# A change to a kernel

A Trainium2 kernel in raw Bass. Each change is traced through the code before it is run; then its result is given, and at the end why.

## The inputs

From the reference program:

~~~python
D_MODEL = 1024
BATCH = 1
SEQ = 512
DEPTH = 1
CHUNK = 64
D_MIX = D_MODEL
HEAD_DIM = 64
ATT_WIDTH = 3 * D_MIX // 8
ATT_HEADS = ATT_WIDTH // HEAD_DIM
ATT_PAST_CHUNKS = 8
ATT_BAND = (ATT_PAST_CHUNKS + 1) * CHUNK
REL_CLIP = 128
ML_WIDTH = 3 * D_MIX // 8
ML_HEADS = ML_WIDTH // HEAD_DIM
CONV_WIDTH = 4
GLA_WIDTH = D_MIX - ATT_WIDTH - ML_WIDTH
GLA_HEADS = 4
GLA_DV = GLA_WIDTH // GLA_HEADS
GLA_DK = GLA_DV // 2
GLA_KW = GLA_HEADS * GLA_DK
GLA_RANK = 16
GLA_TAU = 16.0
IN_SPLITS = (ATT_WIDTH, ATT_WIDTH, ATT_WIDTH, ATT_WIDTH,
             ML_WIDTH, ML_WIDTH, ML_WIDTH, ML_WIDTH, ML_HEADS, ML_HEADS, ML_WIDTH,
             GLA_KW, GLA_KW, GLA_WIDTH, GLA_RANK, GLA_WIDTH)
D_IN = sum(IN_SPLITS)
EPS = 1e-6
NEG = -1e30
DEPTH_2 = 2
MEM_LEN = 256
N_MIXERS = 3
N_MIX_HEADS = 12
MIX_WIDTH = N_MIX_HEADS * HEAD_DIM
N_MEM_HEADS = 4
MEM_WIDTH = N_MEM_HEADS * HEAD_DIM
OUT_WIDTH = MIX_WIDTH + MEM_WIDTH
Q_BLOCK = 128
MLA_Q_RANK = 256
MLA_KV_RANK = 128
def setup_inputs(seed=0):
    out = dict(first_inputs(seed))
    for name, value in second_inputs(seed + 1).items():
        if name != "x":
            out[name + "_2"] = value
    return out
def setup_inputs(seed=0):
    import zlib
    import numpy as np
    out = dict(_drawn_inputs(seed))
    spreads = {}
    factors = {'b_alpha': 3.353,
     'rel_bias': 8.0,
     'mem_norm_2': 8.0,
     'mem_q_gain_2': 8.0,
     'mem_k_gain_2': 8.0,
     'fox_q_gain_2': 3.997,
     'fox_k_gain_2': 4.813,
     'mla_qa_norm_2': 8.0,
     'mla_kva_norm_2': 5.508,
     'mla_q_gain_2': 8.0,
     'mla_k_gain_2': 8.0,
     'ffn_conv_b_2': 5.606}
    for name, (base, spread) in spreads.items():
        noise = np.random.default_rng([zlib.crc32(name.encode()), seed]).standard_normal(out[name].shape)
        drawn = base * np.exp(spread * noise) if base else spread * noise
        out[name] = jnp.asarray(drawn.astype(out[name].dtype))
    for name, factor in factors.items():
        out[name] = (out[name] * factor).astype(out[name].dtype)
    return out
~~~

## The kernel

This version passes the check below. Parts that the changes do not touch are left out, as marked.

~~~python
from contextlib import ExitStack
import numpy as np
import concourse.bass as bass
from concourse import mybir
F32 = mybir.dt.float32
F32R = mybir.dt.float32r
BF16 = mybir.dt.bfloat16
I32 = mybir.dt.int32
ALU = mybir.AluOpType
ACT = mybir.ActivationFunctionType
AX = mybir.AxisListType.X
P = 128
T = 512
D = 1024
# ... lines 15 to 18 left out
def plan_chunks():
    out = []
    def fm(key, name, l, kt, c0, cols):
        for c in range(c0, c0 + cols, P):
            out.append((key, name, l, 0, kt, c, P))
    def tm(key, name, l, c0, cols, step=384):
        for c in range(c0, c0 + cols, step):
            n = min(step, c0 + cols - c)
            for half in range(2):
                out.append((key, name, l, half * 512, 4, c, n))
    fm("memk", "w_mem_kv_2", None, 8, 0, 256)
# ... lines 30 to 46 stand in the diff
        for half in range(2):
            for ct in range(11):
                c = (11 * half + ct) * P
                fm("up", "ffn_w_up_2", l, 8, c, P)
                fm("up", "ffn_w_up_2", l, 8, FF + c, P)
            for m in range(8):
                out.append(("down", "ffn_w_down_2", l, half * 1408, 11, m * P, P))
    fm("ff", "fox_w_in_2", 0, 8, 2304, 128)
    fm("fm", "fox_w_in_2", 0, 8, 2316, 256)
    fm("fqk", "fox_w_in_2", 0, 8, 0, 1536)
    tm("fv", "fox_w_in_2", 0, 1536, 768)
    tail(0)
    fm("ql", "mla_w_in_2", 0, 8, 0, 256)
    fm("kvl", "mla_w_in_2", 0, 8, 256, 128)
# ... lines 61 to 68 left out
def _vecs():
    at = 0
# ... lines 71 to 82 left out
        self.eng, self.used, self.val = eng, False, 0
# ... lines 84 to 89 left out
    def op(self, eng, fn, deps):
        h = Handle(eng)
        flat = list(self.held[eng])
        self.held[eng] = []
        stack = list(deps)
        while stack:
            d = stack.pop()
            if d is None:
                continue
            if isinstance(d, (list, tuple)) and not (len(d) == 3 and d[0] == "dma"):
                stack.extend(d)
                continue
            if isinstance(d, Handle):
                d.used = True
            flat.append(d)
        if eng == "pool" and self.q[eng]:
            self.q[eng][-1][2].used = True
            flat.append(self.q[eng][-1][2])
        self.q[eng].append((fn, flat, h))
        self.end[eng] = h
        return h
# ... lines 111 to 130 left out
        for fn, deps, h in self.q[eng]:
# ... lines 132 to 145 left out
        self.t, self.free = t, []
    def take(self):
        f, self.free = self.free, None
        assert f is not None, "slot in use"
        return f
    def done(self, *hs):
        self.free = list(hs)
# ... lines 153 to 155 left out
    def take(self):
        s = self.s[self.i % len(self.s)]
        self.i += 1
        return s, s.take()
def build(nc, d, out):
# ... lines 161 to 165 left out
    def sbuf(name, shape, dt=F32, scope=None):
        return (scope or ctx).enter_context(nc.sbuf_tensor(name, shape, dt))
    sems = {e: sem("s_" + e) for e in Queues.ENG}
    def mm(o, lhsT, rhs, start, stop, *deps):
        XTRA[0] += lhsT.dtype == F32
        return q.op("pe", lambda e: e.matmul(o, lhsT, rhs, start=start, stop=stop), deps)
    def mmx(o, lhsT, rhs, start, stop, *deps):
        return q.op("pe", lambda e: e.matmul(o, lhsT, rhs, start=start, stop=stop, skip_group_check=True), deps)
    def tr(o, i, ident, *deps):
        return q.op("pe", lambda e: e.transpose(o, i, ident), deps)
    def act(o, i, f, *deps, bias=0.0, scale=1.0, acc=None):
        if acc is None:
            return q.op("act", lambda e: e.activation(o, i, f, bias=bias, scale=scale), deps)
        return q.op("act", lambda e: e.activation(o, i, f, bias=bias, scale=scale, accum_out=acc), deps)
    def acopy(o, i, *deps):
        return q.op("act", lambda e: e.copy(o, i), deps)
    def tt(o, a, b, op, *deps, eng="dve"):
        return q.op(eng, lambda e: e.tensor_tensor(o, a, b, op), deps)
    def ts(o, a, s1, s2, op0, op1, *deps, eng="dve"):
        if op1 is None:
            return q.op(eng, lambda e: e.tensor_scalar(o, a, s1, None, op0), deps)
        return q.op(eng, lambda e: e.tensor_scalar(o, a, s1, s2, op0, op1), deps)
    def stt(o, a, s, b, op0, op1, *deps, eng="dve"):
        return q.op(eng, lambda e: e.scalar_tensor_tensor(out=o, in0=a, scalar=s, in1=b, op0=op0, op1=op1), deps)
    def cp(o, i, *deps, eng="dve"):
        return q.op(eng, lambda e: e.tensor_copy(o, i), deps)
    def recip(o, i, *deps):
        return q.op("dve", lambda e: e.reciprocal(o, i), deps)
    def red(o, i, op, *deps, negate=None):
        return q.op("dve", lambda e: e.tensor_reduce(o, i, AX, op, negate=negate), deps)
# ... lines 196 to 201 left out
    def dma(o, i, s, *deps):
        n = dcount[id(s)] = dcount.get(id(s), 0) + 16
        q.op("sp", lambda e: e.dma_start(o, i).then_inc(s, 16), deps)
        return ("dma", s, n)
    def table(name):
        end = q.end.get("act")
        q.op("act", lambda e: e.preload_act_table_set(name), ())
        if end is not None:
            q.end["act"] = end
    MUL, ADD, SUB, MAX, MIN = ALU.mult, ALU.add, ALU.subtract, ALU.max, ALU.min
    banks = [Slot(ctx.enter_context(nc.psum_tensor(f"bank{i}", [P, 512], F32))) for i in range(8)]
    RA = Ring(banks[0:7])
    stat = banks[7]
    RS, RT, RO = Ring(banks[0:4]), Ring(banks[4:6]), Ring(banks[6:8])
    ident = sbuf("ident", [P, P])
    identb = sbuf("identb", [P, P], BF16)
    maskb = sbuf("maskb", [P, P], BF16)
    ones = sbuf("ones", [P, P])
# ... lines 220 to 222 left out
    small = sbuf("small", [P, 256])
# ... lines 224 to 226 left out
    RST, RHI, RLO = Ring(stage), Ring(whi), Ring(wlo)
    hhi = sbuf("hhi", [P, 8, T], F32R)
    hlo = sbuf("hlo", [P, 8, T], F32R)
    xT = sbuf("xT", [P, 8, T])
    tmp = Ring([Slot(sbuf(f"tmp{i}", [P, T])) for i in range(5)])
# ... lines 232 to 238 left out
    s_stage = [sem(f"s_w{i}") for i in range(3)]
    s_x, s_c, s_m, s_u = sem("s_x"), sem("s_c"), sem("s_m"), sem("s_u")
    s_out = [sem("s_out0"), sem("s_out1")]
    def col(name, i=0, n=P):
        a = VECS[name][0] + i
        return vc[0:n, a:a + 1]
# ... lines 245 to 250 stand in the diff
    l_vc = dma(vc[:], d["vecs"], s_c)
    l_fb = dma(fb[:], d["fox_b_f_2"].rearrange("a n -> n a"), s_c)
    l_c = l_fb
    offs, at = [], 0
    for (_, _, _, _, kt, _, n) in chunks:
        offs.append(at)
        at += P * kt * n
    class W:
        pass
    state = {"next": 0, "loaded": 0, "split": 0}
    staged, ready = {}, {}
    def load(i):
        _, _, _, _, kt, _, n = chunks[i]
        w = kt * n
        s, free = RST.take()
        k = (RST.i - 1) % 3
        src = d["wts"][offs[i]:offs[i] + P * w].rearrange("(p w) -> p w", p=P)
        staged[i] = (s, dma(s.t[:, 0:w], src, s_stage[k], free))
    def split(i):
        _, _, _, _, kt, _, n = chunks[i]
        w = kt * n
        s, l = staged.pop(i)
        hi, f1 = RHI.take()
        lo, f2 = RLO.take()
# ... lines 275 to 278 left out
        o.hi = hi.t[:, 0:w].rearrange("p (k n) -> p k n", k=kt)
        o.lo = lo.t[:, 0:w].rearrange("p (k n) -> p k n", k=kt)
        o.rdy = b
        o.done = lambda h: (hi.done(h), lo.done(h))
        ready[i] = o
    def ahead(i):
        while True:
            n = state["split"]
            if state["loaded"] < min(len(chunks), n + 3):
                load(state["loaded"])
                state["loaded"] += 1
            elif n < len(chunks) and n <= i + 2 and RHI.s[RHI.i % len(RHI.s)].free is not None:
                split(n)
                state["split"] += 1
            else:
                return
    def weights(key):
        i = state["next"]
        state["next"] += 1
        assert chunks[i][0] == key, (chunks[i], key)
        ahead(i)
        return ready.pop(i)
# ... lines 301 to 303 left out
    c0 = mset(ident[:], 0.0)
    c_id = sel(ident[:], [[-1, P]], ALU.not_equal, 1.0, 0, 1, c0)
# ... lines 306 to 309 left out
    c_1 = mset(ones[:], 1.0)
# ... lines 311 to 313 left out
    c_e = mset(epsc[:], EPS)
    C = [c_id, c_idb, c_mk, c_1, c4, c5, c_e]
    def mm3(o, lh, ll, rh, rl, start, stop, *deps):
        mm(o, lh, rh, start, False, *deps)
        mm(o, lh, rl, False, False)
# ... lines 319 to 331 stand in the diff
    early = []
    def fm_first(keys, xh, xl, kt, n, dep, ring=None):
        w2 = [weights(key) for key in keys]
        bs = [(ring or RA).take() for _ in w2]
        for k in range(kt):
            for w, (b, free) in zip(w2, bs):
                h = mm3(b.t[:, 0:n], w.hi[:, k, :], w.lo[:, k, :], xh[:, k, 0:n], xl[:, k, 0:n],
                        k == 0, k == kt - 1, w.rdy, free, at(dep, k))
# ... lines 340 to 356 stand in the diff
        flip[0] += 1
        return acopy(o, i, *deps) if flip[0] % 2 else cp(o, i, *deps)
    def split_bank(b, h, hi, lo, scale=None):
        n = hi.shape[-1]
        if scale is None:
            a = acopy(hi, b.t[:, 0:n], h)
            z = tt(lo, b.t[:, 0:n], hi.bitcast(F32), SUB, a)
        else:
            a = act(hi, b.t[:, 0:n], ACT.Identity, h, scale=scale)
            z = stt(lo, b.t[:, 0:n], scale, hi.bitcast(F32), MUL, SUB, a)
        b.done(z)
        return z
    def rstd_of(o, i, n, *deps):
        a = act(o, i, ACT.Ln, *deps, scale=1.0 / n, bias=epsc[0:i.shape[0], :])
        return act(o, o, ACT.Exp, a, scale=-0.5)
    def token_rms(src, tiles, at, *deps):
        t, free = tmp.take()
        t2, free2 = tmp.take()
        sc = small[:, at:at + 2 * tiles]
        last = None
        for c in range(tiles):
            for hf in range(2):
                last = act((t, t2)[hf].t[:], src[:, c, hf * 512:(hf + 1) * 512], ACT.Square, *deps, free, free2, last,
                           acc=sc[:, 2 * c + hf:2 * c + hf + 1])
        t.done(last)
        t2.done(last)
        a = tt(small[:, at + 16:at + 16 + tiles], small[:, at:at + 2 * tiles:2], small[:, at + 1:at + 2 * tiles:2], ADD, last)
        return rstd_of(small[:, at + 16:at + 16 + tiles], small[:, at + 16:at + 16 + tiles], D, a), at + 16
    def transpose_tokens(src, tiles, ready_, dst, kts=range(8)):
        r = []
# ... lines 387 to 393 stand in the diff
    r, at_ = token_rms(memt, 2, 160, l_mem, C)
    for c in range(2):
        r2 = ts(memt[:, c, :], memt[:, c, :], small[:, at_ + c:at_ + c + 1], None, MUL, None, r, l_c)
    mh = hhi[:].rearrange("p a b -> p (a b)")[:, 0:2048].rearrange("p (k n) -> p k n", k=8)
    ml = hlo[:].rearrange("p a b -> p (a b)")[:, 0:2048].rearrange("p (k n) -> p k n", k=8)
    mr = transpose_tokens(memt, 2, r2, lambda kt, b, h: split_bank(b, h, mh[:, kt, :], ml[:, kt, :], col("mem_norm", kt)))
    r, at_ = token_rms(xt, 4, 0, l_x, C)
    for c in range(4):
        xr2 = ts(yt[:, c, :], xt[:, c, :], small[:, at_ + c:at_ + c + 1], None, MUL, None, r)
    for m in range(2):
        b, h = fm_tile("memk", mh, ml, 8, 256, mr)
        t, free = tmp.take()
        a = act(t.t[:, 0:256], b.t[:, 0:256], ACT.Square, h, free)
        b2, free = RA.take()
        g = mm(b2.t[:, 0:256], blk[:], t.t[:, 0:256], True, True, a, free, C)
        t2, free = tmp.take()
# ... lines 410 to 428 left out
    def attention(name, heads, dst, post=None, side=None):
# ... lines 430 to 432 left out
        biased = any(h.bias for h in heads)
# ... lines 434 to 437 left out
        S, PR, PT, O = {}, {}, {}, {}
# ... lines 439 to 457 left out
        def soft(t):
# ... lines 459 to 462 left out
            if heads[h].bias:
                s_, f2 = st.take()
                ba, bh = heads[h].bias(i, n)
                z = q.op("dve", lambda e: e.tensor_tensor_reduce(s_.t[:, 0:n], b.t[:, 0:n], ba, 1.0, -3e38, ADD,
                                                                 MAX, m), (g, bh, f2))
                b.done(z)
                z = ts(m, m, -1.0, None, MUL, None, z)
                a = act(p_.t[:, 0:n], s_.t[:, 0:n], ACT.Exp, z, free, bias=m, acc=rs[:, h, i:i + 1])
                s_.done(a)
            else:
                z = red(m, b.t[:, 0:n], MAX, g, negate=True)
                a = act(p_.t[:, 0:n], b.t[:, 0:n], ACT.Exp, z, free, bias=m, acc=rs[:, h, i:i + 1])
                b.done(a)
            PR[t] = (p_, a, n)
        def turn(t):
            p_, a, n = PR.pop(t)
            b, free = RT.take()
            for j in range(n // P):
# ... lines 481 to 487 stand in the diff
            h, i = items[t]
            s_, z, n = PT.pop(t)
            if t % 8 == 0:
                O[t // 8] = RO.take()
            b, free = O[t // 8]
            o = b.t[:, ((h % 2) * 4 + i) * 64:((h % 2) * 4 + i) * 64 + 64]
            for j in range(n // P):
                va, vh = heads[h].v(j)
                g = mm(o, s_.t[:, j * P:(j + 1) * P], va, j == 0, j == n // P - 1, z, vh, free)
            s_.done(g)
            if t % 8 == 7:
                h0 = h - 1
                rr = rs[:, h0:h0 + 2, :]
                a = recip(rr, rr, g)
# ... lines 502 to 524 left out
    def sigmoid_den(o, i, *deps):
        a = act(o, i, ACT.Exp, *deps, scale=-1.0)
        return ts(o, o, 1.0, None, ADD, None, a)
    def log_sigmoid(o, i, rows, n, *deps):
        t, free = tmp.take()
        tt_ = t.t[0:rows, 0:n]
        a = act(tt_, i, ACT.Abs, *deps, free)
        a = act(tt_, tt_, ACT.Exp, a, scale=-1.0)
        a = act(tt_, tt_, ACT.Ln, a, bias=1.0)
        z = stt(o, i, 0.0, tt_, MIN, SUB, a)
        t.done(z)
        return z
    q.mark("att1 proj")
    s1 = ExitStack()
    aqT = sbuf("aqT", [P, 3, T], scope=s1)
# ... lines 540 to 546 stand in the diff
        src = d["rel_ext"][hh:hh + 1, 1:513]
        skew = bass.AP(tensor=src.tensor, offset=src.offset, ap=[[1, P], [1, 512]])
        l_u = dma(U[:, hh, :], skew, s_u, bar)
    u_ok = mset(U[0:64, :, 0:64], NEG, l_u)
    q_, k_ = [], []
    fm_first(("aq", "aq"), hhi, hlo, 8, T, hr)
    for m in range(3):
        b, h = fm_tile("aq", hhi, hlo, 8, T, hr)
        z = act(aqT[:, m, :], b.t[:], ACT.Identity, h, scale=0.125)
        b.done(z)
        q_.append(z)
    for m in range(3):
        b, h = fm_tile("ak", hhi, hlo, 8, T)
# ... lines 560 to 582 stand in the diff
        base = U[:, h, n - 1:n]
        return bass.AP(tensor=base.tensor, offset=base.offset, ap=[base.ap[0], [-1, n]]), u_ok
    q.mark("att1")
    def att_head(h):
# ... lines 587 to 594 stand in the diff
    q.barrier()
    sc.close()
    s1.close()
    q.mark("mlstm proj")
    s2 = ExitStack()
    cqk = sbuf("cqk", [P, 6, T], scope=s2)
    mva = sbuf("mva", [P, 4, 6, 65], scope=s2)
# ... lines 602 to 614 stand in the diff
    gml = sbuf("gml", [P, 384], scope=s2)
# ... lines 616 to 667 stand in the diff
    z = q.op("dve", lambda e: e.tensor_tensor_scan(Am[:], ones[0:6, 0:1].to_broadcast([6, T]), aj[:], 0.0, MUL, MAX), (z,))
# ... lines 669 to 674 stand in the diff
    for c in range(4):
        g = tr(b.t[:, 24 + c * 6:24 + c * 6 + 6], em[:, c * P:(c + 1) * P], ident[0:6, 0:6], z_e)
# ... lines 677 to 692 stand in the diff
    mden = sbuf("mden", [P, 6, 4], scope=s2)
    OFF = [0, 512, 896, 1152]
    HS = {}
    def ml_decay(h):
        ab, free = RT.take()
        ga_ = mm(ab.t[:], ident[0:6, h:h + 1].to_broadcast([6, P]), Am[:], True, True, z_A, free, C)
        s_, f2 = scs.take()
        lasts = []
        for J in range(4):
            n = T - J * P
            dt_, free = dts.take()
            a = act(dt_.t[:, 0:n], ab.t[:, J * P:T], ACT.Exp, ga_, c_ok, free, scale=-1.0, bias=acol[:, J, h:h + 1])
            pz = sel(dt_.t[:, 0:P], [[1, P]], ALU.is_ge, 0.0, 0, -1, a)
# ... lines 706 to 712 stand in the diff
        ab.done(a)
        HS[h] = (s_, lasts)
    def ml_out(h):
        s_, lasts = HS.pop(h)
        b, free = RO.take()
        for i in range(4):
            for J in range(i + 1):
                o = OFF[J] + (i - J) * P
                g = mm(b.t[:, i * 65:(i + 1) * 65], s_.t[:, o:o + P], mva[:, J, h, :], J == 0, J == i,
                       lasts[J], mv_[J], free)
        s_.done(g)
        ov = b.t[:, 0:260].rearrange("p (i n) -> p i n", i=4)
        a = act(mden[:, h, :].unsqueeze(2), ov[:, :, 64:65], ACT.Abs, g)
        z = tt(mden[:, h, :].unsqueeze(2), mden[:, h, :].unsqueeze(2), ecol[:, :, h:h + 1], MAX, a, c_ok)
        z = recip(mden[:, h, :], mden[:, h, :], z)
# ... lines 728 to 766 stand in the diff
    ggn = sbuf("ggn", [P, 256], scope=s3)
    hg = sbuf("hg", [P, 4, 4, 64], scope=s3)
    nref = sbuf("nref", [P, 3], scope=s3)
# ... lines 770 to 776 stand in the diff
    mk_ = []
    for li in range(7):
        s = 64 >> li
        nb = P // (2 * s)
        v4 = msk[:, li, :].rearrange("p (a b s) -> p a b s", a=nb, b=2)[:, :, 1, :]
        z = mset(v4, 1.0, z0)
# ... lines 783 to 805 stand in the diff
            LV[li] = (gk, gq, zk, zq, None, None)
            return
        t, free = tmp.take()
        (k2, f1), (q2, f2) = kl.take(), ql.take()
        if li < 7:
            s = 64 >> li
            nb = T // (2 * s)
            bv = bT[:].rearrange("p (a s) -> p a s", s=2 * s)
            tv = t.t[:].rearrange("p (a s) -> p a s", s=2 * s)
            z = tt(tv, bv, bv[:, :, s - 1:s].to_broadcast([P, nb, 2 * s]), SUB, zb, free)
            a = act(t.t[:], t.t[:], ACT.Abs, z)
            a = act(t.t[:], t.t[:], ACT.Exp, a, scale=-1.0)
            zk2 = tt(k2.t[:], gk[:], t.t[:], MUL, a, zk, f1)
            zq2 = tt(q2.t[:], gq[:], t.t[:], MUL, a, zq, f2, eng="pool")
        else:
            J = li - 8
            n = (3 - J) * P
            e_ = bT[:, J * P + 127:J * P + 128]
            zr = ts(nref[:, J:J + 1], e_, -1.0, None, MUL, None, zb)
            a1 = act(t.t[:, 0:P], bT[:, J * P:(J + 1) * P], ACT.Exp, zb, free, scale=-1.0, bias=e_)
            a2 = act(t.t[:, P:T - J * P], bT[:, (J + 1) * P:T], ACT.Exp, zr, bias=nref[:, J:J + 1])
            zk2 = tt(k2.t[:, 0:P], gk[:, J * P:(J + 1) * P], t.t[:, 0:P], MUL, a1, f1)
            zq2 = tt(q2.t[:, 0:n], gq[:, (J + 1) * P:T], t.t[:, P:T - J * P], MUL, a2, f2)
        t.done(zk2, zq2)
        LV[li] = (k2.t, q2.t, zk2, zq2, k2, q2)
    level(8)
    level(9)
    gv_ = []
    for c, (b, h) in enumerate(tm_group("gv", hhi, hlo, 4, 256)):
# ... lines 835 to 851 stand in the diff
    for at_i, li in enumerate(order):
        K_, Q_, zk2, zq2, k2, q2 = LV.pop(li)
        bs = []
        for h in range(4):
            b, free = RA.take()
            hp = slice(32 * h, 32 * h + 32)
            if li >= 8:
                n = (11 - li) * P
                g = mm(b.t[:, 0:n], K_[hp, 0:P], Q_[hp, 0:n], True, True, zk2, zq2, free)
            else:
                for c in range(4):
                    g = mm(b.t[:, c * P:(c + 1) * P], K_[hp, c * P:(c + 1) * P], Q_[hp, c * P:(c + 1) * P], True,
                           True, zk2, zq2, free)
            bs.append((b, g))
        if k2 is not None:
            k2.done(g)
            q2.done(g)
        if at_i + 2 < len(order):
            level(order[at_i + 2])
        for h, (b, g) in enumerate(bs):
            if li >= 8:
                z = evac(AX_[li - 8][:, h, :], b.t[:, 0:n], g)
                ax_[li - 8, h] = z
            else:
                mb = (msk[:, li, :] if li < 7 else ident[:]).bitcast(I32).unsqueeze(1).to_broadcast([P, 4, P])
                bv4 = b.t[:].rearrange("p (c n) -> p c n", c=4)
                z = q.op("dve", lambda e, h=h, mb=mb, bv4=bv4: e.copy_predicated(ATT[:, :, h, :], mb, bv4),
# ... lines 879 to 888 stand in the diff
            for J in range(i):
# ... lines 890 to 903 stand in the diff
    stats = {"pend": []}
    def stat_begin():
        stats["b"], stats["free"] = stat, stat.take()
        stats["n"] = 0
    def stat_add(k, dep):
        t, f2 = tmp.take()
        stats["pend"].append((t, act(t.t[:], xT[:, k, :], ACT.Square, dep, f2)))
    def stat_sum():
        for t, a in stats["pend"]:
            stats["g"] = mm(stat.t[:], ones[:], t.t[:], stats["n"] == 0, stats["n"] == 7, a, stats["free"])
            stats["n"] += 1
            t.done(stats["g"])
        stats["pend"] = []
    def fm_norm(gname, g0):
# ... lines 918 to 920 left out
        rb, f2 = hold.take()
        a = rstd_of(rb.t[:], stat.t[:], D, stats["g"], f2)
        stat.done(a)
        out_ = []
        for k in range(8):
            t, f2 = tmp.take()
            z0_ = stt(t.t[:], xT[:, k, :], col(gname, g0 + k), rb.t[:], MUL, MUL, a, f2, xlast["h"][k])
            a2 = acopy(hhi[:, k, :], t.t[:], z0_)
            z = tt(hlo[:, k, :], t.t[:], hhi[:, k, :].bitcast(F32), SUB, a2, eng="pool" if k % 2 else "dve")
            t.done(z)
            out_.append(z)
        rb.done(z0_)
        return out_
    q.mark("out1")
# ... lines 935 to 947 stand in the diff
            a = act(t.t[:, 0:n], xt[:, c, g0:g0 + n], ACT.Square, z, free, zs_, acc=sqs[:, c, gi:gi + 1])
            t.done(a)
            rs_.append(a)
# ... lines 951 to 958 stand in the diff
        b.done(z)
        stat_sum()
        stat_add(kt, z)
        xz.append(z)
        return z
    stat_begin()
    ahead(state["next"])
    transpose_tokens(xt, 4, r2, to_x)
# ... lines 967 to 970 left out
    mscope.close()
    def head_normed(key, dst, gcol, dep=None, gdep=None):
        b, h = fm_tile(key, hhi, hlo, 8, T, dep)
        t, free = tmp.take()
        a = act(t.t[:], b.t[:], ACT.Square, h, free)
        yield None
        b2, free = RA.take()
        g = mm(b2.t[:], blk[:], t.t[:], True, True, a, free)
        t.done(g)
        t2, free = tmp.take()
# ... lines 981 to 993 left out
        out_, before = [], None
# ... lines 995 to 1002 left out
    def turned_outputs(l, scope):
        yr = Ring([Slot(sbuf(f"y{l}_{i}", [P, 4, P], scope=scope)) for i in range(2)])
        res, used = [None] * 8, {}
        def dst(g):
            s_, free = yr.take()
            used[g] = s_
            return lambda i: s_.t[:, i, :].rearrange("p (h n) -> p h n", h=2), free
        def post(g0, z):
            kt = (g0 + 6) % 8
# ... lines 1012 to 1029 left out
    def ffn(l, final, extra=None):
# ... lines 1031 to 1049 left out
        def gate(ct, tg, zg, tv, zv):
# ... lines 1051 to 1054 left out
            a2 = acopy(ahi[:, ct, :], tg.t[:], z, dlast)
# ... lines 1056 to 1059 left out
        def put_out(m, z):
            b, free = RA.take()
            for c in range(4):
                g2 = tr(b.t[:, c * P:(c + 1) * P], xT[:, m, c * P:(c + 1) * P], ident[:], z, free)
# ... lines 1064 to 1070 left out
        for half_ in range(2):
            fin = []
            behind = None
            for ct in range(11):
# ... lines 1075 to 1078 left out
                tg, zg = conv(b, h, ch)
# ... lines 1080 to 1082 left out
                tv, zv = conv(b, h, 22 + ch)
# ... lines 1084 to 1169 left out
    yr, dst, post = turned_outputs(0, L0)
# ... lines 1171 to 1180 left out
        kk = sbuf("kk", [P, 4, 16], scope=fs)
# ... lines 1182 to 1225 left out
    zg = ts(gq96[:, 0:1], gq96[:, 0:1], 96 ** -0.5, None, MUL, None, l_q)
    def latent(tiles, key, n, gname, base, dep=None):
        bs = []
        b2, f2 = RO.take()
# ... lines 1230 to 1236 left out
        rb, free = hold.take()
# ... lines 1238 to 1240 left out
        for m in range(tiles):
# ... lines 1242 to 1244 left out
            a2 = acopy(lhi[:, base + m, :], t.t[:], z)
# ... lines 1246 to 1254 left out
    b, free = RA.take()
# ... lines 1256 to 1258 left out
    t, free = tmp.take()
    z = cp(t.t[0:32, :], b.t[0:32, :], g, free)
    b.done(z)
    b, free = RA.take()
# ... lines 1263 to 1274 left out
        return tt(x2, t4[2], t4[3], ADD, z3_, z4_, z5_, eng=eng)
# ... lines 1276 to 1279 left out
    GR = {}
    def mla_group(j, ring):
# ... lines 1282 to 1286 left out
        def begin():
            s_ = grp[j % 2]
# ... lines 1289 to 1336 left out
        def scale(x, rr):
# ... lines 1338 to 1359 left out
    def mla_start(h):
# ... lines 1361 to 1363 left out
        s_, nz = GR[h // 4][0:2]
        outs = []
        for src, ring, gi in ((s_.t[0], qh_r, 0), (s_.t[1], kh_r, 1)):
# ... lines 1367 to 1369 left out
            o_, f2 = ring.take()
# ... lines 1371 to 1379 left out
    yr, dst, post = turned_outputs(1, L1)
# ... lines 1381 to 1402 left out
        def _(e):
            q.emit("pool", e, sems)
        @block.tensor
        def _(e):
            q.emit("pe", e, sems)
# ... lines 1408 to 1413 stand in the diff
        parts.append(w[k0:k0 + kt * P, c0:c0 + n].reshape(kt, P, n).transpose(1, 0, 2).reshape(-1))
    vec = np.zeros((P, NVEC), np.float32)
    def put(name, m):
        c, n = VECS[name]
        vec[:, c:c + n] = m
    put("norm_g", a["norm_g"][0].reshape(8, P).T)
    put("conv_w", a["conv_w"][0].reshape(4, 6, P).transpose(2, 1, 0).reshape(P, 24))
# ... lines 1421 to 1425 left out
    put("b_alpha", a["b_alpha"].reshape(1, P).T)
    put("fq", np.tile(a["fox_q_gain_2"][0], 2)[:, None])
# ... lines 1428 to 1451 left out
~~~

## The check

Each version is built for the chip and then run in the instruction-level simulator with its race detector on. The run must end, and the outputs must be finite and agree with the reference within bounds. A version can fail by a data race, a semaphore race, a deadlock, NaN or inf, wrong values, a read of memory that it has not written, or a refusal by the build. The simulator fills memory that was never written with NaN and refuses most reads of bytes that still belong to an earlier tile.

## Change 1, to the kernel above

~~~diff
--- before.py
+++ after.py
@@ -30,17 +30,16 @@
     tm("memv", "w_mem_kv_2", None, 256, 256)
     fm("aq", "w_in", 0, 8, 0, 384)
     fm("ak", "w_in", 0, 8, 384, 384)
+    tm("ag", "w_in", 0, 1152, 384)
     tm("av", "w_in", 0, 768, 384)
-    tm("ag", "w_in", 0, 1152, 384)
+    out.append(("gate", "gates", None, 0, 8, 0, 48))
+    tm("mo", "w_in", 0, 2688, 384)
     fm("mqk", "w_in", 0, 8, 1536, 768)
+    tm("mg", "w_in", 0, 3084, 384)
     tm("mv", "w_in", 0, 2304, 384)
-    tm("mo", "w_in", 0, 2688, 384)
-    fm("gate", "w_in", 0, 8, 3072, 128)
-    tm("mg", "w_in", 0, 3084, 384)
-    fm("ga", "w_in", 0, 8, 3980, 128)
+    tm("gg", "w_in", 0, 3996, 256)
     fm("gqk", "w_in", 0, 8, 3468, 256)
     tm("gv", "w_in", 0, 3724, 256)
-    tm("gg", "w_in", 0, 3996, 256)
     tm("wo1", "w_out", 0, 0, 1024)
     def tail(l):
         fm("wo", "w_out_2", l, 8, 0, 1024)
@@ -245,6 +244,7 @@
     mscope = ExitStack()
     xt = sbuf("xt", [P, 4, D], scope=mscope)
     yt = xT[:].rearrange("p a b -> p (a b)").rearrange("p (c n) -> p c n", c=4)
+    bT = sbuf("bT", [P, T], scope=mscope)
     iscope = ExitStack()
     memt = sbuf("memt", [P, 2, D], scope=iscope)
     l_mem = dma(memt[:], d["mem_2"].rearrange("a (c p) n -> p (a c) n", p=P), s_m)
@@ -319,13 +319,13 @@
         return mm(o, ll, rh, False, stop)
     def at(dep, k):
         return dep[k] if isinstance(dep, list) else dep
-    def fm_tile(key, xh, xl, kt, n, dep=None, ring=None):
+    def fm_tile(key, xh, xl, kt, n, dep=None, ring=None, rows=P):
         if early:
             return early.pop(0)
         w = weights(key)
         b, free = (ring or RA).take()
         for k in range(kt):
-            h = mm3(b.t[:, 0:n], w.hi[:, k, :], w.lo[:, k, :], xh[:, k, 0:n], xl[:, k, 0:n],
+            h = mm3(b.t[0:rows, 0:n], w.hi[:, k, :], w.lo[:, k, :], xh[:, k, 0:n], xl[:, k, 0:n],
                     k == 0, k == kt - 1, w.rdy, free, at(dep, k))
         w.done(h)
         return b, h
@@ -340,17 +340,24 @@
                 if k == kt - 1:
                     w.done(h)
                     early.append((b, h))
-    def tm_group(key, xh, xl, tiles, cols, dep=None):
-        w2 = [weights(key), weights(key)]
+    def tm_group(key, xh, xl, tiles, cols, dep=None, mid=None):
+        w, bs = weights(key), []
         for c in range(tiles):
             b, free = RA.take()
-            for kk in range(8):
-                w = w2[kk // 4]
-                g = mm3(b.t[:, 0:cols], xh[:, kk, c * P:(c + 1) * P], xl[:, kk, c * P:(c + 1) * P],
-                        w.hi[:, kk % 4, :], w.lo[:, kk % 4, :], kk == 0, kk == 7, w.rdy, free, at(dep, kk))
+            bs.append(b)
+            for k in range(4):
+                g = mm3(b.t[:, 0:cols], xh[:, k, c * P:(c + 1) * P], xl[:, k, c * P:(c + 1) * P],
+                        w.hi[:, k, :], w.lo[:, k, :], k == 0, False, w.rdy, free, at(dep, k))
+        w.done(g)
+        if mid:
+            mid()
+        w = weights(key)
+        for c, b in enumerate(bs):
+            for k in range(4):
+                g = mm3(b.t[:, 0:cols], xh[:, k + 4, c * P:(c + 1) * P], xl[:, k + 4, c * P:(c + 1) * P],
+                        w.hi[:, k, :], w.lo[:, k, :], False, k == 3, w.rdy, at(dep, k + 4))
             if c == tiles - 1:
-                w2[0].done(g)
-                w2[1].done(g)
+                w.done(g)
             yield b, g
     flip = [0]
     def evac(o, i, *deps):
@@ -387,7 +394,7 @@
         for kt in kts:
             b, free = RA.take()
             for c in range(tiles):
-                h = tr(b.t[:, c * P:(c + 1) * P], src[:, c, kt * P:(kt + 1) * P], ident[:], ready_, free, C)
+                h = tr(b.t[:, c * P:(c + 1) * P], src[:, c, kt * P:(kt + 1) * P], ident[:], at(ready_, kt), free, C)
             r.append(dst(kt, b, h))
         return r
     q.mark("mem kv")
@@ -481,7 +488,7 @@
                 g = tr(b.t[:, j * P:(j + 1) * P], p_.t[:, j * P:(j + 1) * P], ident[:], a, free)
             p_.done(g)
             s_, f2 = pt.take()
-            z = cp(s_.t[:, 0:n], b.t[:, 0:n], g, f2)
+            z = (acopy if biased else cp)(s_.t[:, 0:n], b.t[:, 0:n], g, f2)
             b.done(z)
             PT[t] = (s_, z, n)
         def pv(t):
@@ -540,7 +547,6 @@
     akT = sbuf("akT", [P, 3, T], scope=s1)
     av = sbuf("av", [P, 4, 384], scope=s1)
     ag = sbuf("ag", [P, 4, 384], scope=s1)
-    ge = sbuf("ge", [P, 4, 384], scope=s1)
     U = sbuf("U", [P, 6, 512], scope=s1)
     bar = q.last()
     for hh in range(6):
@@ -560,23 +566,18 @@
         z = cp(akT[:, m, :], b.t[:], h)
         b.done(z)
         k_.append(z)
+    table("silu_and_others")
+    g_ok = []
+    for c, (b, h) in enumerate(tm_group("ag", hhi, hlo, 4, 384)):
+        a = act(ag[:, c, :], b.t[:, 0:384], ACT.Silu, h)
+        b.done(a)
+        g_ok.append(a)
+    table("natural_log_exp_and_others")
     v_ = []
     for c, (b, h) in enumerate(tm_group("av", hhi, hlo, 4, 384)):
         z = evac(av[:, c, :], b.t[:, 0:384], h)
         b.done(z)
         v_.append(z)
-    for c, (b, h) in enumerate(tm_group("ag", hhi, hlo, 4, 384)):
-        a = act(ge[:, c, :], b.t[:, 0:384], ACT.Exp, h, scale=-1.0)
-        z = cp(ag[:, c, :], b.t[:, 0:384], a)
-        b.done(z)
-    ag_last = [a, z]
-    def gate_part(c):
-        def go():
-            z = ts(ge[:, c], ge[:, c], 1.0, None, ADD, None, ag_last, eng="pool")
-            z = recip(ge[:, c], ge[:, c], z)
-            g_ok.append(tt(ag[:, c], ag[:, c], ge[:, c], MUL, z, eng="pool"))
-        return go
-    g_ok = []
     def half(h):
         return slice(64 * (h % 2), 64 * (h % 2) + 64)
     def u_bias(h, i, n):
@@ -587,8 +588,7 @@
         return Head(lambda i: (aqT[half(h), h // 2, i * P:(i + 1) * P], q_[h // 2]),
                     lambda n: (akT[half(h), h // 2, 0:n], k_[h // 2]),
                     lambda j: (av[:, j, h * 64:(h + 1) * 64], v_[j]),
-                    lambda i: P * (i + 1), bias=lambda i, n: u_bias(h, i, n),
-                    prep=gate_part(h - 1) if 1 <= h <= 4 else None)
+                    lambda i: P * (i + 1), bias=lambda i, n: u_bias(h, i, n))
     sc, fin = attention("att", [att_head(h) for h in range(6)],
                         lambda g: (lambda i: yt[:, i, g * P:(g + 1) * P].rearrange("p (h n) -> p h n", h=2), None))
     ya = tt(yt[:, :, 0:384], yt[:, :, 0:384], ag[:], MUL, fin, g_ok)
@@ -602,13 +602,14 @@
     mo = sbuf("mo", [P, 4, 384], scope=s2)
     mg = sbuf("mg", [P, 4, 384], scope=s2)
     hm = sbuf("hm", [P, 4, 6, 64], scope=s2)
-    gts = sbuf("gts", [12, T], scope=s2)
+    gts = sbuf("gts", [48, T], scope=s2)
+    wal = sbuf("wal", [48, P], scope=s2)
     fr = sbuf("fr", [6, T], scope=s2)
     lf = fr
     FF_ = sbuf("Fsum", [6, T], scope=s2)
     aj = sbuf("aj", [6, T], scope=s2)
     Am = sbuf("Am", [6, T], scope=s2)
-    em = sbuf("em", [6, T], scope=s2)
+    em = FF_
     bg = sbuf("bg", [12, 1], scope=s2)
     acol = sbuf("acol", [P, 4, 6], scope=s2)
     ecol = sbuf("ecol", [P, 4, 6], scope=s2)
@@ -616,52 +617,33 @@
     bar = q.last()
     l_g = dma(bg[:], d["b_gates"].rearrange("a n -> n a"), s_u, bar)
     l_g = dma(gml[:], d["ml_norm_g"][0:1, :].to_broadcast([P, 384]), s_u, bar)
+    l_g = dma(wal[32:48, :], d["w_alpha"].rearrange("a r n -> (a r) n"), s_u, bar)
     o6 = c_1
     onesv = mset(mva[:, :, :, 64:65], 1.0)
-    cq_, late = [], []
-    for m in range(6):
-        b, h = fm_tile("mqk", hhi, hlo, 8, T)
+    b, h = fm_tile("gate", hhi, hlo, 8, T, rows=48)
+    a = act(gts[0:12, :], b.t[0:12, :], ACT.Identity, h, l_g, bias=bg[:, 0:1])
+    a_ga = acopy(gts[32:48, :], b.t[32:48, :], h)
+    b.done(a_ga)
+    mo_ = []
+    def gate_rows():
+        b, free = RA.take()
+        g = mm(b.t[0:6, :], ident[0:12, 6:12], gts[0:12, :], True, True, a, free, C)
+        b2, free = RA.take()
+        g2 = mm(b2.t[:], wal[32:48, :], gts[32:48, :], True, True, a_ga, free, l_g)
+        z = acopy(fr[:], b.t[0:6, :], g)
+        b.done(z)
         t, free = tmp.take()
-        x_ = t.t
-        a = act(x_[:], b.t[:], ACT.Identity, h, free, l_c, scale=col("conv_w", 4 * m + 3))
-        z = a
-        for s in range(1, 4):
-            z = stt(x_[:, s:T], b.t[:, 0:T - s], col("conv_w", 4 * m + 3 - s), x_[:, s:T], MUL, ADD, z)
-        b.done(z)
-        t2, free = tmp.take()
-        a = act(t2.t[:], x_[:], ACT.Exp, z, free, scale=-1.0)
-        z = ts(t2.t[:], t2.t[:], 1.0, None, ADD, None, a, eng="pool")
-        def finish(m=m, x_=x_, t=t, t2=t2, z=z):
-            z = recip(t2.t[:], t2.t[:], z)
-            if m < 3:
-                z = tt(cqk[:, m, :], x_[:], t2.t[:], MUL, z, eng="pool")
-            else:
-                z = stt(cqk[:, m, :], x_[:], 0.125, t2.t[:], MUL, MUL, z)
-            t.done(z)
-            t2.done(z)
-            cq_.append(z)
-        if late:
-            late.pop()()
-        late.append(finish)
-    late.pop()()
-    mv_ = []
-    for c, (b, h) in enumerate(tm_group("mv", hhi, hlo, 4, 384)):
-        z = evac(mva[:, c, :, 0:64], b.t[:, 0:384].rearrange("p (h n) -> p h n", h=6), h, onesv)
-        b.done(z)
-        mv_.append(z)
-    mo_ = []
-    for c, (b, h) in enumerate(tm_group("mo", hhi, hlo, 4, 384)):
-        z = sigmoid_den(mo[:, c, :], b.t[:, 0:384], h)
-        b.done(z)
-        mo_.append(z)
-    b, h = fm_tile("gate", hhi, hlo, 8, T)
-    a = act(gts[:], b.t[0:12, :], ACT.Identity, h, l_g, bias=bg[:, 0:1])
-    b.done(a)
-    b, free = RA.take()
-    g = mm(b.t[0:6, :], ident[0:12, 6:12], gts[:], True, True, a, free, C)
-    a = acopy(fr[:], b.t[0:6, :], g)
-    b.done(a)
-    z = log_sigmoid(lf[:], fr[:], 6, T, a)
+        z2 = act(t.t[:], b2.t[:], ACT.Identity, g2, free, l_c, bias=col("b_alpha"))
+        b2.done(z2)
+        pend.extend([z, t, z2])
+    pend = []
+    for c, (b, h) in enumerate(tm_group("mo", hhi, hlo, 4, 384, mid=gate_rows)):
+        a = act(mo[:, c, :], b.t[:, 0:384], ACT.Exp, h, scale=-1.0)
+        b.done(a)
+        mo_.append(ts(mo[:, c, :], mo[:, c, :], 1.0, None, ADD, None, a, eng="pool"))
+    z, t_al, z2 = pend
+    al_ = t_al.t[:]
+    z = log_sigmoid(lf[:], fr[:], 6, T, z)
     z = q.op("dve", lambda e: e.tensor_tensor_scan(FF_[:], ones[0:6, 0:1].to_broadcast([6, T]), lf[:], 0.0, MUL, ADD), (z, o6))
     z = tt(aj[:], gts[0:6, :], FF_[:], SUB, z)
     z_a = z
@@ -669,6 +651,29 @@
     z_A = z
     z = tt(em[:], FF_[:], Am[:], ADD, z)
     z_e = act(em[:], em[:], ACT.Exp, z, scale=-1.0)
+    z = log_sigmoid(al_, al_, P, T, z2)
+    z = ts(al_, al_, 1.0 / 16.0, None, MUL, None, z)
+    zb = q.op("dve", lambda e: e.tensor_tensor_scan(bT[:], ones[:, 0:1].to_broadcast([P, T]), al_, 0.0, MUL,
+                                                    ADD), (z, c_1))
+    t_al.done(zb)
+    table("silu_and_others")
+    cq_ = []
+    for m in range(6):
+        b, h = fm_tile("mqk", hhi, hlo, 8, T)
+        t, free = tmp.take()
+        x_ = t.t
+        z = act(x_[:], b.t[:], ACT.Identity, h, free, l_c, scale=col("conv_w", 4 * m + 3))
+        for s in range(1, 4):
+            z = stt(x_[:, s:T], b.t[:, 0:T - s], col("conv_w", 4 * m + 3 - s), x_[:, s:T], MUL, ADD, z)
+        b.done(z)
+        a = act(cqk[:, m, :], x_[:], ACT.Silu, z)
+        t.done(a)
+        cq_.append(a)
+    mg_ = []
+    for c, (b, h) in enumerate(tm_group("mg", hhi, hlo, 4, 384)):
+        a = act(mg[:, c, :], b.t[:, 0:384], ACT.Silu, h)
+        b.done(a)
+        mg_.append(tt(mg[:, c, :], mg[:, c, :], gml[:], MUL, a, l_g, eng="pool"))
     b, free = RA.take()
     for c in range(4):
         tr(b.t[:, c * 6:c * 6 + 6], aj[:, c * P:(c + 1) * P], ident[0:6, 0:6], z_a, free)
@@ -677,16 +682,12 @@
     z = cp(acol[:].rearrange("p a b -> p (a b)"), b.t[:, 0:24], g)
     c_ok = cp(ecol[:].rearrange("p a b -> p (a b)"), b.t[:, 24:48], g)
     b.done(c_ok)
-    mg_ = []
-    for c, (b, h) in enumerate(tm_group("mg", hhi, hlo, 4, 384)):
-        t, free = tmp.take()
-        z = sigmoid_den(t.t[:, 0:384], b.t[:, 0:384], h, free)
-        z = tt(mo[:, c, :], mo[:, c, :], t.t[:, 0:384], MUL, z, mo_[c])
-        t.done(z)
-        z = recip(mo[:, c, :], mo[:, c, :], z)
-        z = tt(mg[:, c, :], b.t[:, 0:384], mo[:, c, :], MUL, z)
+    table("natural_log_exp_and_others")
+    mv_ = []
+    for c, (b, h) in enumerate(tm_group("mv", hhi, hlo, 4, 384)):
+        z = evac(mva[:, c, :, 0:64], b.t[:, 0:384].rearrange("p (h n) -> p h n", h=6), h, onesv)
         b.done(z)
-        mg_.append(z)
+        mv_.append(z)
     q.mark("mlstm core")
     dts = Ring([Slot(sbuf(f"dt{i}", [P, T], scope=s2)) for i in range(3)])
     scs = Ring([Slot(sbuf(f"scm{i}", [P, 1280], scope=s2)) for i in range(2)])
@@ -706,7 +707,7 @@
             b, free = RS.take()
             g = mm(b.t[:, 0:n], cqk[half(h), 3 + h // 2, J * P:(J + 1) * P], cqk[half(h), h // 2, J * P:T],
                    True, True, cq_[h // 2], cq_[3 + h // 2], free)
-            z = tt(s_.t[:, OFF[J]:OFF[J] + n], b.t[:, 0:n], dt_.t[:, 0:n], MUL, g, pz, a, f2)
+            z = stt(s_.t[:, OFF[J]:OFF[J] + n], b.t[:, 0:n], 0.125, dt_.t[:, 0:n], MUL, MUL, g, pz, a, f2)
             b.done(z)
             dt_.done(z)
             lasts.append(z)
@@ -728,39 +729,46 @@
         z = tt(hm[:, :, h, :], ov[:, :, 0:64], mden[:, h, :].unsqueeze(2).to_broadcast([P, 4, 64]), MUL, z)
         b.done(z)
         return z
-    ml_ok = []
-    for h in range(7):
+    ml_ok, nrm, ym = [], {}, [ya]
+    def ml_norm(h):
+        x_ = hm[:, :, h, :]
+        r = small[:, 32 + 4 * h:36 + 4 * h]
+        t, free = tmp.take()
+        tv = t.t[:, 0:256].rearrange("p (i n) -> p i n", i=4)
+        a = act(tv, x_, ACT.Square, ml_ok[h], free)
+        mh_ = mo[:, :, h * 64:(h + 1) * 64]
+        zr = recip(mh_, mh_, mo_)
+        gh_ = mg[:, :, h * 64:(h + 1) * 64]
+        zg = tt(gh_, gh_, mh_, MUL, zr, mg_, eng="pool")
+        z = red(r, tv, ADD, a)
+        t.done(z)
+        nrm[h] = (rstd_of(r, r, 64, z), zg)
+    def ml_last(h):
+        x_ = hm[:, :, h, :]
+        a, zg = nrm[h]
+        z = tt(x_, x_, small[:, 32 + 4 * h:36 + 4 * h].unsqueeze(2).to_broadcast([P, 4, 64]), MUL, a)
+        ym.append(tt(yt[:, :, 384 + h * 64:448 + h * 64], x_, mg[:, :, h * 64:(h + 1) * 64], MUL, z, zg))
+    for h in range(9):
         if h < 6:
             ml_decay(h)
-        if h > 0:
+        if 1 <= h <= 6:
             ml_ok.append(ml_out(h - 1))
-    def head_norm(hv, sq, rows, groups, n, *deps):
-        a = act(sq, hv, ACT.Square, *deps)
-        z = red(rows, sq, ADD, a)
-        return rstd_of(rows, rows, n, z)
-    hv = hm[:].rearrange("p i h n -> p (i h) n")
-    sq = mo[:].rearrange("p i (h n) -> p (i h) n", h=6)
-    a = head_norm(hv, sq, small[:, 32:56], 24, 64, ml_ok, mg_)
-    z = tt(hv, hv, small[:, 32:56].unsqueeze(2).to_broadcast([P, 24, 64]), MUL, a)
-    gb = gml[:].unsqueeze(1).to_broadcast([P, 4, 384])
-    hf_ = hm[:].rearrange("p i h n -> p i (h n)")
-    z2 = tt(mg[:], mg[:], gb, MUL, mg_, l_g)
-    ym = [tt(yt[:, :, 384:768], hf_, mg[:], MUL, z, z2), ya]
+        if h == 6:
+            ahead(state["next"])
+        if 2 <= h <= 7:
+            ml_norm(h - 2)
+        if h >= 3:
+            ml_last(h - 3)
     q.barrier()
     s2.close()
     def turn_y(y, kts, *deps):
-        return transpose_tokens(y, 4, deps, lambda kt, b, h: split_bank(b, h, hhi[:, kt, :], hlo[:, kt, :]), kts)
+        return transpose_tokens(y, 4, tuple(deps), lambda kt, b, h: split_bank(b, h, hhi[:, kt, :], hlo[:, kt, :]), kts)
     q.mark("gla")
     s3 = ExitStack()
     gq = sbuf("gq", [P, T], scope=s3)
     gk = sbuf("gk", [P, T], scope=s3)
     gv = sbuf("gv", [P, 4, 256], scope=s3)
     gg = sbuf("gg", [P, 4, 256], scope=s3)
-    ge2 = sbuf("ge2", [P, 4, 256], scope=s3)
-    gaT = sbuf("gaT", [16, T], scope=s3)
-    wal = sbuf("wal", [16, P], scope=s3)
-    pre = sbuf("pre", [P, T], scope=s3)
-    bT = sbuf("bT", [P, T], scope=s3)
     ATT = sbuf("ATT", [P, 4, 4, P], scope=s3)
     AX_ = [sbuf(f"AX{J}", [P, 4, (3 - J) * P], scope=s3) for J in range(3)]
     msk = sbuf("msk", [P, 7, P], scope=s3)
@@ -770,7 +778,6 @@
     kl = Ring([Slot(sbuf(f"kl{i}", [P, T], scope=s3)) for i in range(2)])
     ql = Ring([Slot(sbuf(f"ql{i}", [P, T], scope=s3)) for i in range(2)])
     bar = q.last()
-    l_a = dma(wal[:], d["w_alpha"].rearrange("a r n -> (a r) n"), s_u, bar)
     l_a = dma(ggn[:], d["gla_norm_g"][0:1, :].to_broadcast([P, 256]), s_u, bar)
     z0 = mset(msk[:], 0.0)
     z1 = mset(ATT[:], 0.0)
@@ -783,23 +790,19 @@
         z = sel(v4, [[-2 * s, nb], [0, s]], ALU.is_ge, 0.0, 0, 1, z)
         z = sel(v4, [[2 * s, nb], [0, s]], ALU.is_ge, 0.0, s - 1, -1, z)
         mk_.append(z)
-    b, h = fm_tile("ga", hhi, hlo, 8, T)
-    a = acopy(gaT[:], b.t[0:16, :], h)
-    b.done(a)
+    table("silu_and_others")
+    gg_ok = []
+    for c, (b, h) in enumerate(tm_group("gg", hhi, hlo, 4, 256)):
+        a = act(gg[:, c, :], b.t[:, 0:256], ACT.Silu, h)
+        b.done(a)
+        gg_ok.append(tt(gg[:, c, :], gg[:, c, :], ggn[:], MUL, a, l_a, eng="pool"))
+    table("natural_log_exp_and_others")
     b, h = fm_tile("gqk", hhi, hlo, 8, T)
     zq = act(gq[:], b.t[:], ACT.Identity, h, scale=32 ** -0.5)
     b.done(zq)
-    b, free = RA.take()
-    g = mm(b.t[:], wal[:], gaT[:], True, True, a, free, l_a)
-    a = act(pre[:], b.t[:], ACT.Identity, g, l_c, bias=col("b_alpha"))
-    b.done(a)
     b, h = fm_tile("gqk", hhi, hlo, 8, T)
     zk = cp(gk[:], b.t[:], h)
     b.done(zk)
-    z = log_sigmoid(pre[:], pre[:], P, T, a)
-    z = ts(pre[:], pre[:], 1.0 / 16.0, None, MUL, None, z)
-    zb = q.op("dve", lambda e: e.tensor_tensor_scan(bT[:], ones[:, 0:1].to_broadcast([P, T]), pre[:], 0.0, MUL,
-                                                    ADD), (z, c_1))
     LV = {}
     def level(li):
         if li == 7:
@@ -835,17 +838,7 @@
         z = evac(gv[:, c, :], b.t[:, 0:256], h)
         b.done(z)
         gv_.append(z)
-    for c, (b, h) in enumerate(tm_group("gg", hhi, hlo, 4, 256)):
-        a = act(ge2[:, c, :], b.t[:, 0:256], ACT.Exp, h, scale=-1.0)
-        z = cp(gg[:, c, :], b.t[:, 0:256], a)
-        b.done(z)
-    gg_last = [a, z]
     yr = turn_y(yt, range(0, 6), ym)
-    def gg_gate():
-        z = ts(ge2[:], ge2[:], 1.0, None, ADD, None, gg_last, eng="pool")
-        z = recip(ge2[:], ge2[:], z)
-        z = tt(gg[:], gg[:], ge2[:], MUL, z, eng="pool")
-        return tt(gg[:], gg[:], ggn[:].unsqueeze(1).to_broadcast([P, 4, 256]), MUL, z, l_a, eng="pool")
     ax_ = {}
     prev = {h: z1 for h in range(4)}
     order = [8, 9, 10, 0, 1, 2, 3, 4, 5, 6, 7]
@@ -879,10 +872,12 @@
                          (g, mk_[li] if li < 7 else None, prev[h]))
                 prev[h] = z
             b.done(z)
-        if at_i == 4:
-            gg_ok = gg_gate()
-    gz = []
-    for i in range(4):
+    ahead(state["next"])
+    gn, yz = {}, []
+    def gla_last(i):
+        z = tt(hg[:, i], hg[:, i], small[:, 64 + 4 * i:68 + 4 * i].unsqueeze(2).to_broadcast([P, 4, 64]), MUL, gn[i])
+        yz.append(tt(yt[:, i, 768:1024], hg[:, i].rearrange("p h n -> p (h n)"), gg[:, i, :], MUL, z, gg_ok))
+    for at_i, i in enumerate((3, 2, 1, 0)):
         b, free = RA.take()
         for h in range(4):
             o = b.t[:, h * 64:(h + 1) * 64]
@@ -890,14 +885,17 @@
                 mm(o, AX_[J][:, h, (i - J - 1) * P:(i - J) * P], gv[:, J, h * 64:(h + 1) * 64], J == 0, False,
                    ax_[J, h], gv_[J], free)
             g = mm(o, ATT[:, i, h, :], gv[:, i, h * 64:(h + 1) * 64], i == 0, True, prev[h], gv_[i], free)
-        z = evac(hg[:, i, :, :], b.t[:, 0:256].rearrange("p (h n) -> p h n", h=4), g)
+        z = cp(hg[:, i, :, :], b.t[:, 0:256].rearrange("p (h n) -> p h n", h=4), g)
         b.done(z)
-        gz.append(z)
-    hv = hg[:].rearrange("p i h n -> p (i h) n")
-    sq = ge2[:].rearrange("p i (h n) -> p (i h) n", h=4)
-    a = head_norm(hv, sq, small[:, 64:80], 16, 64, gz, gg_ok)
-    z = tt(hv, hv, small[:, 64:80].unsqueeze(2).to_broadcast([P, 16, 64]), MUL, a)
-    yz = tt(yt[:, :, 768:1024], hg[:].rearrange("p i h n -> p i (h n)"), gg[:], MUL, z)
+        t, free = tmp.take()
+        r = small[:, 64 + 4 * i:68 + 4 * i]
+        a = act(t.t[:, 0:256], hg[:, i].rearrange("p h n -> p (h n)"), ACT.Square, z, free)
+        z = red(r, t.t[:, 0:256].rearrange("p (h n) -> p h n", h=4), ADD, a)
+        t.done(z)
+        gn[i] = rstd_of(r, r, 64, z)
+        if at_i:
+            gla_last(i + 1)
+    gla_last(0)
     q.barrier()
     s3.close()
     xlast = {"h": [None] * 8}
@@ -935,13 +933,13 @@
     s4 = ExitStack()
     fgr = sbuf("fgr", [P, D], scope=s4)
     l_f = dma(fgr[:], d["final_g"].rearrange("(a n) -> a n", a=1).to_broadcast([P, D]), s_u, q.last())
-    yr = yr + turn_y(yt, range(6, 8), yz)
+    turn_last = lambda: yr.extend(turn_y(yt, range(6, 8), yz))
     rs_ = []
     sqs = small[:, 96:112].rearrange("p (c g) -> p c g", c=4)
     zs_ = mset(sqs, 0.0, q.last())
     for gi, g0 in enumerate((0, 384, 768)):
         n = min(384, D - g0)
-        for c, (b, h) in enumerate(tm_group("wo1", hhi, hlo, 4, n, yr)):
+        for c, (b, h) in enumerate(tm_group("wo1", hhi, hlo, 4, n, yr, turn_last if gi == 0 else None)):
             z = tt(xt[:, c, g0:g0 + n], b.t[:, 0:n], xt[:, c, g0:g0 + n], ADD, h)
             b.done(z)
             t, free = tmp.take()
@@ -951,8 +949,12 @@
     z = red(small[:, 112:116], sqs, ADD, rs_)
     r = rstd_of(small[:, 112:116], small[:, 112:116], D, z)
     at_ = 112
-    for c in range(4):
-        r2 = stt(xt[:, c, :], xt[:, c, :], small[:, at_ + c:at_ + c + 1], fgr[:], MUL, MUL, r, l_f)
+    r2 = []
+    for o in range(0, D, 256):
+        for c in range(4):
+            xc = xt[:, c, o:o + 256]
+            z = stt(xc, xc, small[:, at_ + c:at_ + c + 1], fgr[:, o:o + 256], MUL, MUL, r, l_f)
+        r2 += [z, z]
     xz = []
     def to_x(kt, b, h):
         z = evac(xT[:, kt, :], b.t[:], h)
@@ -1408,6 +1410,8 @@
     ctx.close()
 def lay_out(inputs):
     a = {k: np.asarray(v) for k, v in inputs.items()}
+    a["gates"] = np.concatenate([a["w_in"][0][:, 3072:3084], np.zeros((D, 20), np.float32),
+                                 a["w_in"][0][:, 3980:3996]], axis=1)
     parts = []
     for _, name, l, k0, kt, c0, n in plan_chunks():
         w = a[name] if l is None else a[name][l]
~~~

### Trace

1. Hunks in order.
 - Chunk plan: ag before av; one 48-column "gate" chunk from "gates"; mo, mqk, mg, mv, gg, gqk, gv reordered; "ga" removed.
 - `bT` ([P,512] F32, 2 KiB) moves to `mscope`.
 - `fm_tile` gains `rows`.
 - `tm_group` runs half by half, holds all its banks and takes `mid`.
 - `transpose_tokens` picks its dependency per kt.
 - `turn` evacuates with ACT when `biased`.
 - att: `ge` and `gate_part` go; Silu into `ag` with two table loads.
 - mlstm: `gts` and `wal` are [48,·], `em = FF_`, alpha path moved here, Silu for cqk and mg, mv last.
 - `ml_decay`: 0.125 folded in. Core: per-head norm in `ml_norm` and `ml_last`.
 - gla: buffers `ge2`, `gaT`, `wal`, `pre` removed; Silu for gg; tail per i in order 3,2,1,0.
 - out1: `turn_last` as `mid`; final scale in 256-column pieces, `r2` a list.
 - `lay_out`: builds `gates`.

2. Do the plan and the consumers agree? `weights` asserts `chunks[i][0] == key`. Plan: aq×3, ak×3, ag×2, av×2, gate, mo×2, mqk×6, mg×2, mv×2, gg×2, gqk×2, gv×2, wo1×6. Code: fm_first takes two aq and fm_tile pops them from `early`, then aq, ak×3, ag, av, gate, mo, mqk×6, mg, mv, gg, gqk, gqk, gv, wo1 with three groups of two. These agree.

3. Is the gates layout right? The tuple `("gate", "gates", None, 0, 8, 0, 48)` follows (key, name, l, k0, kt, c, n). Column offsets: 4·384 = 1536; four ML blocks reach 3072; 12 gate columns to 3084; mg to 3468; q and k 128 each to 3724; v to 3980; rank 16 to 3996. `gates` is 12 + 20 zeros + 16 = 48 wide, so rank rows land at output partitions 32 to 47. With l None, `a[name]` is the new array, created before the loop. The split width w = 8·48 = 384 fits buffers that hold 1536. What `lay_out` returns is left out.

4. Are the 48-row operands legal and written? `h = mm3(b.t[0:rows, ...])` writes rows 0:48. ACT reads 0:12 and 32:48, both starting on quadrant boundaries. `g2` uses `wal[32:48, :]` and `gts[32:48, :]`, both starting at partition 32, K=16; the Trainium skill's TensorE page gives row tiles at 0/32/64/96. Rows 12:32 of gts and 0:32 of wal are never written, but reads are `gts[0:12]`, `gts[0:6]` and the 32:48 slices only. `g2` waits on `l_g`, the third s_u DMA, so its count covers all three. That DMA waits on `bar`, taken after the barrier that ended s1. The next s_u increments come in gla after `q.barrier()`, with `bar`, so every l_g waiter has passed.

5. Do late-bound names in `gate_rows` hold? It reads `a`, `a_ga` and `pend` from build. The generator body, `mid` included, runs on the first next(), before the loop rebinds `a`; so `a` is the gate activation. `pend = []` precedes that call. `b`, `free`, `z`, `t` are local. It stores [z, t, z2], unpacked as `z, t_al, z2`.

6. Can `tm_group` exhaust the banks? RA has 7 slots. For mo, say the gate tile is slot 0 (done at `a_ga`); the tiles hold 1 to 4; gate_rows takes 5 and 6, and both are done inside it. The next take is slot 0. For wo1: four held, turn_last takes two, each released in `split_bank`, and the loop body releases all four before the next group. Accumulation groups sit in separate banks, so `start` of one clears no bits of another. The memv and fv loops are left out in part, so whether they take RA banks while tiles are held is not shown.

7. Weights: the first half calls `w.done(g)` before the second `weights(key)`, so fewer slots are held than before. The added `ahead(state["next"])` calls split only while `RHI...free is not None` and return otherwise. `load` keeps loaded < split+3, which three stage slots satisfy.

8. Is `dep` complete on second halves? In wo1, `yr` has 6 entries; k = 0..3 index it first. `turn_last` then extends that same list to 8, and `at(dep, k + 4)` reads 4..7. The lambda's `yr` is rebound only later by `turned_outputs`. `turn_y` passes a tuple, so `at` returns all of `ym` or `yz`; memt and yt pass one Handle, returned whole. `r2` gets [z,z] per 256 columns, eight entries, one per kt; z is the c=3 operation, last on VectorE, which the skill calls strict FIFO.

9. `em = FF_`: FF_ is read by the `aj` subtraction, then by `tt(em, FF_, Am)` in place after the Am scan. No later reader of the old FF_ exists. In-place is element by element.

10. Alpha path: `t_al` comes from tmp (5 slots) and stays taken through two log_sigmoids that each take one and release it; the mo loop takes none. `t_al.done(zb)` follows the scan reading it. bT is written by `zb`, and `level` waits on `zb`. mscope closes after out1, later than every printed read.

11. Table windows. Before the mqk load, ACT's queue holds mo Exp, log_sigmoid Abs/Exp/Ln, z_e Exp and alpha's Abs/Exp/Ln. Then silu: Identity, Silu. Natural_log_exp reloads before mv and `ml_decay` Exp. In att and gla only Silu and copies fall between the loads. No Exp or Ln lies inside a silu window. Whether the builder knows "silu_and_others" is not shown by the printed lines.

12. mqk: Identity into x_, three shifted stt, `b.done(z)`, Silu into cqk, `t.done(a)`. The k half loses its 0.125; `stt(s_..., b.t, 0.125, dt_, MUL, MUL)` restores it once, with one PSUM input, which VectorE allows.

13. Core loop, h = 0..8: decay 0..5; out at 1..6 gives 0..5; norm at 2..7; last at 3..8. At h=2: decay 2, out 1, norm 0, `ml_ok[0]` present. At h=8 only `ml_last(5)`. `recip(mh_, mh_, mo_)` waits on the pool adds; zg on pool waits for zr and `mg_`; `ml_last` waits on zg and the rstd, which follows the Square reading hm, so the in-place hm multiply has no open reader. small columns 32..55 are disjoint per head. The product silu(mg)·gml·sigmoid(mo)·norm(h) equals the old one.

14. gla tail: i = 3,2,1,0 with gla_last(3), (2), (1), then (0). hg[:, i] is multiplied after gn[i], which follows its Square. gg waits on gg_ok. `yt[:, i, 768:1024]` is disjoint from the 0:768 that the earlier transposes read. `turn_y` overwrites hhi after PE transposes queued behind the last gv matmul; MATMULs complete in order, so the WAR closes.

15. Removed waits: `ag_last`, `gg_last` and the old l_a for wal go with their buffers. ya waits on the new g_ok list. Biased `acopy` in `turn` waits on g and f2 as `cp` did, and `pv` waits on the stored handle.

16. Space: s1 loses 6 KiB and gains 2; s3 shrinks; s2 adds bT 2 KiB and wal 0.5 KiB against em's 2 KiB, net 512 bytes. The total cannot be formed.

17. Weighing: no printed line shows a failure. The riskiest new access is wo1's second half reading hhi 6 and 7, closed by `yr.extend` together with `at(dep, k + 4)`. Remaining doubt rests on left-out tm_group users, 512 bytes in s2 and the table name. The forecast is a pass.

Verdict before the run: it passes the check (chance of passing: 83 in 100).

### Result

The version failed with a data race.

~~~text
RaceCondition: Single-core race (core 0)
READ(gk) without proper synchronization with prior op WRITE(gk) which is DVE instruction #250, but this READ is only synchronized with DVE instructions through #247.
Prior Instruction I-3234 : DVE TensorCopy wait:S[s_pe]>=177 out=[dt.float32@gk_set:[[512, 128], [1, 512]]] in=[dt.float32@bank0_set:[[512, 128], [1, 512]]]  update:S[s_dve]++1
Current Instruction I-3237 : DVE TensorTensor wait:S[s_act]>=216 out=[dt.float32@kl0_set:[[512, 128], [1, 128]]] in=[dt.float32@gk_set:[[512, 128], [1, 128]], dt.float32@tmp2_set:[[512, 128], [1, 128]]] op=AluOpType.mult  update:S[s_dve]++1
~~~

## Trying a fix

The message puts the write of `gk` at DVE #250, the TensorCopy `zk` from bank0. The read is `zk2` of `level(8)`, writing kl0; it waits only for ACT 216 and is ordered only through DVE #247. In the branch `li >= 8`, `zk2` names `a1` and `f1`, not `zk`. Before the change, `zb` was issued on VectorE after `zk`, so `a1`, waiting on `zb`, carried the copy's completion with it. The change moved the `zb` scan to the mlstm part, ahead of `zk`, and that cover went. Queue order does not complete the copy before the read. The repair can wait on `zk` at the read; moving the scan back would undo the change. `zq2` needs nothing: `zq` precedes `a2` on ScalarE. The other levels name `zk` and `zq`.

~~~diff
--- before.py
+++ after.py
@@ -828,5 +828,5 @@
             a1 = act(t.t[:, 0:P], bT[:, J * P:(J + 1) * P], ACT.Exp, zb, free, scale=-1.0, bias=e_)
             a2 = act(t.t[:, P:T - J * P], bT[:, (J + 1) * P:T], ACT.Exp, zr, bias=nref[:, J:J + 1])
-            zk2 = tt(k2.t[:, 0:P], gk[:, J * P:(J + 1) * P], t.t[:, 0:P], MUL, a1, f1)
+            zk2 = tt(k2.t[:, 0:P], gk[:, J * P:(J + 1) * P], t.t[:, 0:P], MUL, a1, zk, f1)
             zq2 = tt(q2.t[:, 0:n], gq[:, (J + 1) * P:T], t.t[:, P:T - J * P], MUL, a2, f2)
         t.done(zk2, zq2)
~~~

The multiply now waits for the copy that fills `gk`, at levels 8, 9 and 10 alike. `zk` is issued earlier on the same engine and waits only for its matmuls, so no cycle arises, and its handle is already used by the lower levels. No buffer or count of slots changes. The remaining risk is a second lost transitive order behind this first race; the printed mlstm, gla-tail and out1 dependencies show none, so a pass is expected. Chance of passing: 86 in 100.

The patched version passed the check.

The run confirms that the named wait removes the race and that the check finds no second fault behind it; the patched version was not run on a chip. The wait cures the fault and keeps the early `zb` scan. At levels 9 and 10 it is redundant, since their `a1` follows level 8's `a2` and so `zr`, issued after `zk`.

## Why change 1 failed

The deciding rule is the race detector's: queue order does not synchronise a VectorE read with an earlier VectorE write. The Trainium skill's VectorE page agrees that the DRAIN does not make such a read safe. Before the change, `log_sigmoid`, the scaling and the scan stood behind the copy, and `a1`'s wait on the scan therefore covered the copy too.

Chip harm is unclear: `zr` is queued between the two operations, and the page measured that one intervening operation removes the stale read, but gives no guarantee.

The trace in hindsight. Step 10 went wrong by stopping at "bT is written by `zb`, and `level` waits on `zb`". It checked the moved buffer and never asked what else that wait had ordered. Step 15 listed removed handles but not the order lost by the move. No step visited the unchanged `zk2` line for levels 8 to 10.

The printed code showed it: the branch `if li < 7` names `zk` and `zq`, while the other branch names only `a1, f1` and `a2, f2`. Setting the two side by side exposes the reliance, which the patched version ends by naming `zk`.

Step 17's "no printed line shows a failure" was therefore false. It then ranked the wo1 read as the riskiest access, though its wait was explicit.

To carry over. When a change moves a producer chain earlier, list every read that waited on its last handle and check whether another operand's writer was covered only because it stood before that handle on the same queue. On VectorE, a read of what an earlier VectorE operation wrote needs a wait that reaches that write, or an explicit drain between the two.
